# Expert-weight streaming in the MoE phase: transfers split into parts with their own semaphores, bounded DMAs in flight, and regrouped TensorE waits

A Trainium2 kernel in raw Bass, reviewed for correctness before it was run.

## The reference

~~~python
import jax, jax.numpy as jnp
from jax import lax
import numpy as np
D_MODEL = 1024
BATCH = 1
SEQ = 512
DEPTH = 1
D_MIX = D_MODEL
M_HEADS = 4
M_HEAD_DIM = 128
D_MLSTM = M_HEADS * M_HEAD_DIM
D_GMLP = D_MIX - D_MLSTM
G_GROUPS = 4
G_DIM = D_GMLP // G_GROUPS
CHUNK = 128
CONV_K = 4
N_EXPERTS = 32
TOP_K = 4
D_FF = D_MODEL
SWIGLU_LIMIT = 7.0
SWIGLU_ALPHA = 1.702
MOE_BLOCK = 128
EPS = 1e-6
PROJ_SIZES = (D_MLSTM, D_MLSTM, D_MLSTM, D_MLSTM, M_HEADS, M_HEADS, D_GMLP, D_GMLP)
D_PROJ = sum(PROJ_SIZES)
kernel_name = "hybrid_mlstm_gmlp_moe"
def rms_norm(x, gain):
    xf = x.astype(jnp.float32)
    y = xf * lax.rsqrt(jnp.mean(xf * xf, axis=-1, keepdims=True) + EPS)
    return (y * gain).astype(x.dtype)
def layer_norm(x, gain):
    xf = x.astype(jnp.float32)
    mu = jnp.mean(xf, axis=-1, keepdims=True)
    xc = xf - mu
    y = xc * lax.rsqrt(jnp.mean(xc * xc, axis=-1, keepdims=True) + EPS)
    return (y * gain).astype(x.dtype)
def causal_dwconv(x, w):
    S = x.shape[1]
    xp = jnp.pad(x, ((0, 0), (CONV_K - 1, 0), (0, 0)))
    y = xp[:, 0:S] * w[0]
    for j in range(1, CONV_K):
        y = y + xp[:, j:j + S] * w[j]
    return y
def mlstm_chunkwise(q, k, v, i_pre, f_pre):
    B, S, H, DH = q.shape
    nc = S // CHUNK
    out_dtype = q.dtype
    def chunks(t):
        return t.astype(jnp.float32).reshape(B, nc, CHUNK, H, DH).transpose(0, 3, 1, 2, 4)
    q = chunks(q)
    k = chunks(k) * (DH ** -0.5)
    v = chunks(v)
    log_i = i_pre.astype(jnp.float32).reshape(B, nc, CHUNK, H).transpose(0, 3, 1, 2)
    log_f = jax.nn.log_sigmoid(f_pre.astype(jnp.float32)).reshape(B, nc, CHUNK, H).transpose(0, 3, 1, 2)
    b = jnp.cumsum(log_f, axis=-1)
    b_last = b[..., -1]
    g = b_last[..., None] - b + log_i
    m_loc = jnp.max(g, axis=-1)
    w_loc = jnp.exp(g - m_loc[..., None])
    C_loc = jnp.einsum('bhcs,bhcsv,bhcsk->bhcvk', w_loc, v, k)
    n_loc = jnp.einsum('bhcs,bhcsk->bhck', w_loc, k)
    def step(carry, inp):
        C, n, m = carry
        Cl, nl, ml, bl = inp
        m_new = jnp.maximum(bl + m, ml)
        a = jnp.exp(bl + m - m_new)
        c = jnp.exp(ml - m_new)
        C_new = a[..., None, None] * C + c[..., None, None] * Cl
        n_new = a[..., None] * n + c[..., None] * nl
        return (C_new, n_new, m_new), (C, n, m)
    init = (jnp.zeros((B, H, DH, DH), jnp.float32),
            jnp.zeros((B, H, DH), jnp.float32),
            jnp.zeros((B, H), jnp.float32))
    xs = (jnp.moveaxis(C_loc, 2, 0), jnp.moveaxis(n_loc, 2, 0),
          jnp.moveaxis(m_loc, 2, 0), jnp.moveaxis(b_last, 2, 0))
    _, (C_prev, n_prev, m_prev) = lax.scan(step, init, xs)
    C_prev = jnp.moveaxis(C_prev, 0, 2)
    n_prev = jnp.moveaxis(n_prev, 0, 2)
    m_prev = jnp.moveaxis(m_prev, 0, 2)
    causal = jnp.tril(jnp.ones((CHUNK, CHUNK), dtype=bool))
    D = jnp.where(causal, b[..., :, None] - b[..., None, :] + log_i[..., None, :], -jnp.inf)
    a_inter = b + m_prev[..., None]
    m = jnp.maximum(a_inter, jnp.max(D, axis=-1))
    W = jnp.exp(D - m[..., None]) * jnp.einsum('bhctd,bhcsd->bhcts', q, k)
    inter = jnp.exp(a_inter - m)
    num = (jnp.einsum('bhcts,bhcsv->bhctv', W, v)
           + inter[..., None] * jnp.einsum('bhcvk,bhctk->bhctv', C_prev, q))
    den = jnp.sum(W, axis=-1) + inter * jnp.einsum('bhck,bhctk->bhct', n_prev, q)
    h = num / jnp.maximum(jnp.abs(den), jnp.exp(-m))[..., None]
    return h.transpose(0, 2, 3, 1, 4).reshape(B, S, H, DH).astype(out_dtype)
def spatial_gating(u, vg, ln_gain, w_spatial, b_spatial, out_gain):
    B, S, _ = u.shape
    nc = S // CHUNK
    u = jax.nn.gelu(u)
    vg = layer_norm(jax.nn.gelu(vg), ln_gain)
    vc = vg.reshape(B, nc, CHUNK, G_GROUPS, G_DIM)
    causal = jnp.tril(jnp.ones((CHUNK, CHUNK), dtype=bool))
    w = jnp.where(causal[None], w_spatial, 0.0)
    mixed = jnp.einsum('gts,bcsgd->bctgd', w, vc) + b_spatial.T[:, :, None]
    return rms_norm(u * mixed.reshape(B, S, D_GMLP), out_gain)
def hybrid_mixer(xn, w_in, conv_qk, b_igate, b_fgate, mlstm_norm_gain,
                 gmlp_ln_gain, w_spatial, b_spatial, gmlp_out_gain, w_out):
    B, S, _ = xn.shape
    proj = xn @ w_in
    splits = np.cumsum(PROJ_SIZES)[:-1].tolist()
    q, k, v, o, ig, fg, u, vg = jnp.split(proj, splits, axis=-1)
    qk = jax.nn.silu(causal_dwconv(jnp.concatenate([q, k], axis=-1), conv_qk))
    q, k = jnp.split(qk, 2, axis=-1)
    heads = lambda t: t.reshape(B, S, M_HEADS, M_HEAD_DIM)
    h = mlstm_chunkwise(heads(q), heads(k), heads(v), ig + b_igate, fg + b_fgate)
    h = layer_norm(h, mlstm_norm_gain)
    h_m = jax.nn.sigmoid(o) * h.reshape(B, S, D_MLSTM)
    h_g = spatial_gating(u, vg, gmlp_ln_gain, w_spatial, b_spatial, gmlp_out_gain)
    return jnp.concatenate([h_m, h_g], axis=-1) @ w_out
def moe_ffn(x, w_router, b_router, w_up, b_up, w_down, b_down):
    T, D = x.shape
    logits = (x @ w_router + b_router).astype(jnp.float32)
    top_logit, top_idx = lax.top_k(logits, TOP_K)
    gate = jax.nn.softmax(top_logit, axis=-1).astype(x.dtype)
    A = T * TOP_K
    flat_e = top_idx.reshape(A)
    flat_tok = jnp.arange(A, dtype=jnp.int32) // TOP_K
    flat_g = gate.reshape(A)
    order = jnp.argsort(flat_e)
    se, stok, sg = flat_e[order], flat_tok[order], flat_g[order]
    counts = jnp.bincount(flat_e, length=N_EXPERTS)
    padded = (counts + MOE_BLOCK - 1) // MOE_BLOCK * MOE_BLOCK
    start = jnp.cumsum(counts) - counts
    pend = jnp.cumsum(padded)
    pstart = pend - padded
    dest = pstart[se] + (jnp.arange(A) - start[se])
    n_blocks = -(-A // MOE_BLOCK) + N_EXPERTS
    nbuf = n_blocks * MOE_BLOCK
    tok_buf = jnp.zeros((nbuf,), jnp.int32).at[dest].set(stok)
    g_buf = jnp.zeros((nbuf,), x.dtype).at[dest].set(sg)
    block_e = jnp.minimum(jnp.searchsorted(pend, jnp.arange(n_blocks) * MOE_BLOCK, side='right'),
                          N_EXPERTS - 1)
    def block_fn(args):
        toks, g, e = args
        xb = x[toks]
        hb = xb @ w_up[e] + b_up[e]
        h_glu, h_lin = jnp.split(hb, 2, axis=-1)
        h_glu = jnp.minimum(h_glu, SWIGLU_LIMIT)
        h_lin = jnp.clip(h_lin, -SWIGLU_LIMIT, SWIGLU_LIMIT)
        act = h_glu * jax.nn.sigmoid(SWIGLU_ALPHA * h_glu) * (h_lin + 1.0)
        return (act @ w_down[e] + b_down[e]) * g[:, None]
    yb = lax.map(block_fn, (tok_buf.reshape(n_blocks, MOE_BLOCK),
                            g_buf.reshape(n_blocks, MOE_BLOCK), block_e))
    return jax.ops.segment_sum(yb.reshape(nbuf, D), tok_buf, num_segments=T)
def setup_inputs(seed: int = 0) -> dict:
    key = jax.random.key(seed)
    ks = jax.random.split(key, 24)
    nrm = lambda k, shape, s: jax.random.normal(k, shape, jnp.float32) * s
    L = DEPTH
    return {
        "x": nrm(ks[0], (BATCH, SEQ, D_MODEL), 1.0),
        "norm1_gain": 1.0 + nrm(ks[1], (L, D_MODEL), 0.05),
        "w_in": nrm(ks[2], (L, D_MODEL, D_PROJ), D_MODEL ** -0.5),
        "conv_qk": nrm(ks[3], (L, CONV_K, 2 * D_MLSTM), CONV_K ** -0.5),
        "b_igate": nrm(ks[4], (L, M_HEADS), 0.1),
        "b_fgate": jnp.linspace(3.0, 6.0, M_HEADS, dtype=jnp.float32)[None] + nrm(ks[5], (L, M_HEADS), 0.1),
        "mlstm_norm_gain": 1.0 + nrm(ks[6], (L, M_HEADS, M_HEAD_DIM), 0.05),
        "gmlp_ln_gain": 1.0 + nrm(ks[7], (L, D_GMLP), 0.05),
        "w_spatial": nrm(ks[8], (L, G_GROUPS, CHUNK, CHUNK), CHUNK ** -0.5),
        "b_spatial": 1.0 + nrm(ks[9], (L, G_GROUPS, CHUNK), 0.1),
        "gmlp_out_gain": 1.0 + nrm(ks[10], (L, D_GMLP), 0.05),
        "w_out": nrm(ks[11], (L, D_MIX, D_MODEL), D_MIX ** -0.5),
        "norm2_gain": 1.0 + nrm(ks[12], (L, D_MODEL), 0.05),
        "w_router": nrm(ks[13], (L, D_MODEL, N_EXPERTS), D_MODEL ** -0.5),
        "b_router": nrm(ks[14], (L, N_EXPERTS), 0.01),
        "w_up": nrm(ks[15], (L, N_EXPERTS, D_MODEL, 2 * D_FF), D_MODEL ** -0.5),
        "b_up": nrm(ks[16], (L, N_EXPERTS, 2 * D_FF), 0.02),
        "w_down": nrm(ks[17], (L, N_EXPERTS, D_FF, D_MODEL), D_FF ** -0.5),
        "b_down": nrm(ks[18], (L, N_EXPERTS, D_MODEL), 0.02),
        "final_gain": 1.0 + nrm(ks[19], (D_MODEL,), 0.05),
    }
def reference(x, norm1_gain, w_in, conv_qk, b_igate, b_fgate, mlstm_norm_gain, gmlp_ln_gain,
              w_spatial, b_spatial, gmlp_out_gain, w_out, norm2_gain, w_router, b_router,
              w_up, b_up, w_down, b_down, final_gain):
    B, S, D = x.shape
    h = x
    for l in range(DEPTH):
        xn = rms_norm(h, norm1_gain[l])
        h = h + hybrid_mixer(xn, w_in[l], conv_qk[l], b_igate[l], b_fgate[l], mlstm_norm_gain[l],
                             gmlp_ln_gain[l], w_spatial[l], b_spatial[l], gmlp_out_gain[l], w_out[l])
        hn = rms_norm(h, norm2_gain[l])
        h = h + moe_ffn(hn.reshape(B * S, D), w_router[l], b_router[l], w_up[l], b_up[l],
                        w_down[l], b_down[l]).reshape(B, S, D)
    return rms_norm(h, final_gain)
_drawn_inputs = setup_inputs
def setup_inputs(seed=0):
    import zlib
    import numpy as np
    out = dict(_drawn_inputs(seed))
    spreads = {}
    factors = {'b_igate': 64.0, 'b_up': 6.246, 'b_down': 7.218}
    for name, (base, spread) in spreads.items():
        noise = np.random.default_rng([zlib.crc32(name.encode()), seed]).standard_normal(out[name].shape)
        drawn = base * np.exp(spread * noise) if base else spread * noise
        out[name] = __import__('jax').numpy.asarray(drawn.astype(out[name].dtype))
    for name, factor in factors.items():
        out[name] = (out[name] * factor).astype(out[name].dtype)
    return out
~~~

## The kernel before

This version passed the check below.

Parts that the change does not touch are left out, as marked.

~~~python
import concourse.bass as bass
from concourse import mybir
from contextlib import ExitStack
f32 = mybir.dt.float32
i32 = mybir.dt.int32
u32 = mybir.dt.uint32
ALU = mybir.AluOpType
ACT = mybir.ActivationFunctionType
AXX = mybir.AxisListType.X
P = 128
T = 512
D = 1024
NT = T // P
NK = D // P
H = 4
HD = 128
DH = H * HD
NE = 32
TOPK = 4
BT = 32
NBMAX = T * TOPK // BT + NE
NROW = (T + BT) * H
QC = D // H
LIMIT = 7.0
ALPHA = 1.702
EPS = 1e-6
BIG = 3.0e38
def hybrid_layer(nc, x, norm1_gain, w_in, conv_qk, b_igate, b_fgate, mlstm_norm_gain, gmlp_ln_gain,
                 w_spatial, b_spatial, gmlp_out_gain, w_out, norm2_gain, w_router, b_router,
                 w_up, b_up, w_down, b_down, final_gain, out):
    ctx = ExitStack()
    with ctx:
        def sb(name, shape, dt=f32):
            return ctx.enter_context(nc.sbuf_tensor(name, shape, dt))
        def sem(name):
            return ctx.enter_context(nc.semaphore(name))
        def sems(name, n):
            return [sem(f"{name}{i}") for i in range(n)]
        hres = nc.dram_tensor("hres", (NROW, QC), f32, kind="Internal").ap()
        hsrow = nc.dram_tensor("hsrow", (NROW, QC), f32, kind="Internal").ap()
        WSZ = 24576
        W = [sb("W0", [P, WSZ]), sb("W1", [P, WSZ])]
        UPH = NK * 2 * 512
        def up_half(par, h):
            return W[par][:, UPH * h:UPH * (h + 1)].rearrange("p (k g c) -> p k g c", k=NK, g=2)
        def down(par):
            return W[par][:, 2 * UPH:3 * UPH].rearrange("p (k n) -> p k n", k=NK)
        ident = sb("ident", [P, P])
# ... lines 49 to 65 left out
        bias_up = [m(512), m(512)]
        bias_dn = [m(QC), m(QC)]
        off[0] = 0
        vaug = m(NT * H * 129).rearrange("p (c h d) -> p c h d", c=NT, h=H)
        wspT = m(DH)
        lng = m(DH)
        tri, maskneg = m(P), m(P)
        rowsT = m(60)
        bg = m(8)
        gf = m(32).rearrange("p (c n) -> p c n", c=NT)
        gtmp = m(16).rearrange("p (c h) -> p c h", c=NT)
        lf = m(16)
        rtok = m(16)
        tq = m(64).rearrange("p (q c h) -> p q c h", q=4, c=NT)
        st = m(64)
        R = W[1]
        xnT = R[:, 0:4096].rearrange("p (k t) -> p k t", k=NK)
        hcat = R[:, 0:4096].rearrange("p (c n) -> p c n", c=NT)
        qkpre = R[:, 4096:8216].rearrange("p (f t) -> p f t", f=8)
        WT = R[:, 4096:6144].rearrange("p (c n) -> p c n", c=NT)
        kw = R[:, 6144:7680].rearrange("p (c n) -> p c n", c=3)
        logits = R[:, 7680:7808].rearrange("p (c n) -> p c n", c=NT)
        qkT = R[:, 8216:12312].rearrange("p (f t) -> p f t", f=8)
        osig = R[:, 12312:14360].rearrange("p (c n) -> p c n", c=NT)
        sigtmp = R[:, 12312:13336].rearrange("p (b n) -> p b n", b=2)
        ug = R[:, 14360:16408].rearrange("p (c n) -> p c n", c=NT)
        vg = R[:, 16408:18456].rearrange("p (c n) -> p c n", c=NT)
        G = R[:, 18456:24576]
        xin = G[:, 0:4096].rearrange("p (c n) -> p c n", c=NT)
        cm = [G[0:H, 768 * i:768 * (i + 1)].rearrange("p (c t) -> p c t", c=NT) for i in range(2)]
        Q = G[0:H, 1536:3584].rearrange("p (q c t) -> p q c t", q=4, c=NT)
        bT = G[0:H, 3584:4096].rearrange("p (c t) -> p c t", c=NT)
        mp = G[0:H, 4096:4101]
        Ml = G[0:H, 4104:4108]
        AT = G[:, 0:1024].rearrange("p (b n) -> p b n", b=2)
        ND = G[:, 1024:1540].rearrange("p (h d) -> p h d", h=H)
        Cst = G[:, 1540:2056].rearrange("p (h d) -> p h d", h=H)
        hnT = G[:, 2572:4620].rearrange("p (b k t) -> p b k t", b=2, k=NK)
        negM = G[0:H, 4620:5132].rearrange("p (c t) -> p c t", c=NT)
        wr = G[:, 5136:5392].rearrange("p (k n) -> p k n", k=NK)
        rb = G[:, 5392:5424]
        wg = G[:, 5424:5488].rearrange("p (k n) -> p k n", k=NK)
        sel = G[0:H, 5608:6120].rearrange("p (h t) -> p h t", h=H)
        grp = [W[0][:, 4096 * i:4096 * (i + 1)].rearrange("p (k n) -> p k n", k=NK) for i in range(6)]
        QG, KG, VG, VGG, UG, OG = 4, 5, 0, 1, 2, 3
        wo = W[0][:, 2 * UPH:3 * UPH].rearrange("p (k n) -> p k n", k=NK)
        S = W[0][:, UPH:2 * UPH]
        xres = S[:, 0:4096].rearrange("p (c n) -> p c n", c=NT)
        HT = S[:, 4096:6144].rearrange("p (b k t) -> p b k t", b=2, k=NK)
        HS = S[:, 6144:8192].rearrange("p (b n) -> p b n", b=2)
        vsqj = G[:, 2056:2568]
        sq1k = R[:, 16408:17432]
        wsp_src = ug[:, 0, :].rearrange("p (g s) -> p g s", g=H)
        rows_src = ug[0:60, 1, 0:P]
        st_f = W[0][:, 9216:9220]
        off[0] = 8216
        def r(n):
            off[0] += n
            return R[:, off[0] - n:off[0]]
        v8 = r(32).rearrange("p (c n) -> p c n", c=NT)
        i8 = r(32).bitcast(u32).rearrange("p (c n) -> p c n", c=NT)
        idxf = r(16).rearrange("p (c k) -> p c k", c=NT)
        gate = r(16).rearrange("p (c k) -> p c k", c=NT)
        gsum = r(4)
        grec = r(4)
        OH = r(512).rearrange("p (c k e) -> p c k e", c=NT, k=TOPK)
        OHD = r(512).rearrange("p (c k e) -> p c k e", c=NT, k=TOPK)
        Mk = r(128).rearrange("p (c e) -> p c e", c=NT)
        pos = r(128).rearrange("p (c e) -> p c e", c=NT)
        iota_i = r(96).bitcast(i32)
        iota_f = r(96)
        tokm_i = r(4).bitcast(i32)
        tokm = r(4)
        part_i = r(4).bitcast(i32)
        partf = r(4)
        ones = r(128)
        stri = r(128)
        tre = r(36)
        cnt = r(8)
        cnt_i = cnt.bitcast(i32)
        nbb = r(128)
        bbs = r(36)
        dest = r(16)
        lo, hi = r(16), r(16)
        Ue = r(2048).rearrange("p (a j t) -> p a j t", a=16, j=H)
        Gv = r(3072).rearrange("p (a w g) -> p a w g", a=16, w=2)
        rowf = r(96)
        zrow = r(256)
        B = [ctx.enter_context(nc.psum_tensor(f"B{i}", [P, 512], f32)) for i in range(8)]
        s_x = sems("s_x", NT)
        s_rows, s_wg, s_small, s_wsp, s_wr = sem("s_rows"), sem("s_wg"), sem("s_small"), sem("s_wsp"), sem("s_wr")
        s_grp = sems("s_grp", 6)
        s_wo, s_xres = sem("s_wo"), sem("s_xres")
        s_const = sem("s_const")
        s_xsq, s_xs, s_xT, s_xTe = sem("s_xsq"), sem("s_xs"), sem("s_xT"), sem("s_xTe")
        s_rT, s_rTe = sem("s_rT"), sem("s_rTe")
        s_gates, s_gneg, s_gln, s_lf = sem("s_gates"), sem("s_gneg"), sem("s_gln"), sem("s_lf")
        s_btok, s_rtok, s_rbT, s_q, s_tq, s_tqe = (sem("s_btok"), sem("s_rtok"), sem("s_rbT"), sem("s_q"),
                                                  sem("s_tq"), sem("s_tqe"))
        s_proj, s_pev = sem("s_proj"), sem("s_pev")
        s_conv, s_sig, s_qk = sem("s_conv"), sem("s_sig"), sem("s_qk")
        s_vnm, s_vsq, s_vh = sem("s_vnm"), sem("s_vsq"), sem("s_vh")
        s_wspT, s_wspe, s_wspm = sem("s_wspT"), sem("s_wspe"), sem("s_wspm")
        s_sp, s_hg, s_hsq, s_hgr = sem("s_sp"), sem("s_hg"), sem("s_hsq"), sem("s_hgr")
        s_nm, s_s, s_k = sem("s_nm"), sem("s_s"), sem("s_k")
        s_at, s_e, s_wt, s_kw = sem("s_at"), sem("s_e"), sem("s_wt"), sem("s_kw")
        s_p, s_nd = sem("s_p"), sem("s_nd")
        s_xc, s_lsq, s_hm = sem("s_xc"), sem("s_lsq"), sem("s_hm")
        s_hT, s_hTe, s_out, s_h, s_h2, s_hs = (sem("s_hT"), sem("s_hTe"), sem("s_out"), sem("s_h"), sem("s_h2"),
                                              sem("s_hs"))
        s_nT, s_nTe, s_lg, s_lge = sem("s_nT"), sem("s_nTe"), sem("s_lg"), sem("s_lge")
        s_rowst = sems("s_rowst", NT)
        s_trash = sem("s_trash")
        s_z = sem("s_z")
        s_rc, s_v8, s_ex = sem("s_rc"), sem("s_v8"), sem("s_ex")
        s_mk, s_cnt, s_nbb, s_bb, s_tab0, s_ug, s_tabs, s_tab = (sem("s_mk"), sem("s_cnt"), sem("s_nbb"), sem("s_bb"),
                                                                sem("s_tab0"), sem("s_ug"), sem("s_tabs"), sem("s_tab"))
        s_up = [sems(f"s_up{par}_", 2) for par in range(2)]
        s_dn = sems("s_dn", 2)
        s_bias = sems("s_bias", 2)
        s_eused, s_bused = sem("s_eused"), sem("s_bused")
        m_xg, m_xp, m_xT = sem("m_xg"), sem("m_xp"), sem("m_xT")
        m_u = sems("m_u", 2)
        m_z, m_gl, m_sg, m_lc, m_t, m_act = (sems(n, 2) for n in ("m_z", "m_gl", "m_sg", "m_lc", "m_t", "m_act"))
        m_A, m_aT = sems("m_A", 2), sems("m_aT", 2)
        m_y, m_yb, m_ys, m_sc, m_is, m_ig = sem("m_y"), sem("m_yb"), sem("m_ys"), sem("m_sc"), sem("m_is"), sem("m_ig")
        m_sd = sem("m_sd")
        f_in = sems("f_in", NT)
        f_gain, f_sq, f_out = sem("f_gain"), sem("f_sq"), sem("f_out")
        f_ready, f_y, f_r = sem("f_ready"), sem("f_y"), sem("f_r")
        s_xr, s_vr, s_hsr, s_lr, s_hr = sem("s_xr"), sem("s_vr"), sem("s_hsr"), sem("s_lr"), sem("s_hr")
        ch = {n: sem(f"chain_{n}") for n in ("dve", "pool", "act")}
        def chained(eng, name):
            n = [0]
            def link(ins):
                n[0] += 1
                ins.then_inc(ch[name], 1)
                eng.wait_ge(ch[name], n[0])
            return link
        def wcols(c0):
            return w_in[0, :, c0:c0 + 512].rearrange("(k p) n -> p k n", p=P)
        def load_up(eng, par, h, e):
            src = w_up[0, e].rearrange("e (k p) (g h c) -> (e p) g h k c", p=P, g=2, h=2)
            for g in range(2):
                eng.dma_start(up_half(par, h)[:, :, g, :], src[:, g, h]).then_inc(s_up[par][h], 16)
        def load_down(eng, par, e):
            eng.dma_start(down(par), w_down[0, e].rearrange("e (k p) n -> (e p) k n", p=P)).then_inc(s_dn[par], 16)
        def load_bias(eng, par, e):
            up = b_up[0, e].rearrange("e (a j c) -> (e j) a c", j=H, c=128)
            dn = b_down[0, e].rearrange("e (j c) -> (e j) c", j=H)
            for j in range(H):
                eng.dma_start(bias_up[par][BT * j:BT * (j + 1), :].rearrange("p (a c) -> p a c", c=128),
                              up[j:j + 1].broadcast_to([BT, 4, 128])).then_inc(s_bias[par], 16)
                eng.dma_start(bias_dn[par][BT * j:BT * (j + 1), :],
                              dn[j:j + 1].broadcast_to([BT, QC])).then_inc(s_bias[par], 16)
        NBIAS = 2 * H * 16
        block = ctx.enter_context(nc.Block())
        @block.sync
        def _(sp):
            for c in range(NT):
                sp.dma_start(xin[:, c, :], x[0, P * c:P * (c + 1), :]).then_inc(s_x[c], 16)
            for slot, c0 in ((QG, 0), (KG, 512), (VG, 1024), (VGG, 2568), (UG, 2056), (OG, 1536)):
                sp.dma_start(grp[slot], wcols(c0)).then_inc(s_grp[slot], 16)
            sp.wait_ge(s_proj, 8)
            sp.dma_start(wo, w_out[0].rearrange("(k p) n -> p k n", p=P)).then_inc(s_wo, 16)
            sp.wait_ge(s_proj, 16)
            load_up(sp, 0, 0, slice(0, 1))
            sp.wait_ge(s_proj, 24)
            for c in range(NT):
                sp.dma_start(xres[:, c, :], x[0, P * c:P * (c + 1), :]).then_inc(s_xres, 16)
            for c in range(NT):
                sp.wait_ge(s_hs, c + 1)
                rows = slice(P * H * c, P * H * (c + 1))
                sp.dma_start(hres[rows, :].rearrange("(p j) n -> p (j n)", j=H), xres[:, c, :]).then_inc(s_rowst[c], 16)
                sp.dma_start(hsrow[rows, :].rearrange("(p j) n -> p (j n)", j=H), HS[:, c % 2, :])\
                    .then_inc(s_rowst[c], 16)
            sp.wait_ge(s_out, 2 * NT)
            load_down(sp, 0, slice(0, 1))
            for c in range(NT):
                sp.wait_ge(s_rowst[c], 32)
            sp.wait_ge(s_lge, NT)
            load_up(sp, 0, 1, slice(0, 1))
            load_bias(sp, 0, slice(0, 1))
            load_bias(sp, 1, slice(1, 2))
            sp.wait_ge(s_tab, 1)
            sp.wait_ge(s_trash, 32)
            load_up(sp, 1, 0, slice(1, 2))
            load_up(sp, 1, 1, slice(1, 2))
            load_down(sp, 1, slice(1, 2))
            with sp.Fori(1, NE // 2) as i:
                for par in range(2):
                    sp.wait_ge(s_bused, 2 * i + (par - 1))
                    sp.wait_ge(s_eused, 2 * i + (par - 1))
                    e = bass.ts(2 * i + par, 1)
                    load_up(sp, par, 0, e)
                    load_up(sp, par, 1, e)
                    load_down(sp, par, e)
                    load_bias(sp, par, e)
            sp.wait_ge(s_eused, NE - 1)
            sp.dma_start(W[0][:, 4096:5120], final_gain.rearrange("(a n) -> a n", a=1).broadcast_to([P, D]))\
                .then_inc(f_gain, 16)
            sp.wait_ge(f_ready, 1)
            for c in range(NT):
                rows = slice(P * H * c, P * H * (c + 1))
                sp.dma_start(W[0][:, D * c:D * (c + 1)], hres[rows, :].rearrange("(p j) n -> p (j n)", j=H))\
                    .then_inc(f_in[c], 16)
            for c in range(NT):
                sp.wait_ge(f_y, c + 1)
                sp.dma_start(out[0, P * c:P * (c + 1), :], W[0][:, D * c:D * (c + 1)]).then_inc(f_out, 16)
            sp.wait_ge(f_out, 16 * NT)
        @block.gpsimd
        def _(pool):
            link = chained(pool, "pool")
            link(pool.memset(half[:], -0.5))
            link(pool.memset(ident[:], 0.0))
            pool.affine_select(out=ident[:], in_=ident[:], compare_op=ALU.not_equal, fill=1.0, base=0,
                               pattern=[[-1, P]], channel_multiplier=1).then_inc(s_const, 1)
            link(pool.memset(tri, 1.0))
            pool.affine_select(out=tri, in_=tri, compare_op=ALU.is_ge, fill=0.0, base=0,
                               pattern=[[1, P]], channel_multiplier=-1).then_inc(s_const, 1)
            link(pool.memset(maskneg, 0.0))
            pool.affine_select(out=maskneg, in_=maskneg, compare_op=ALU.is_ge, fill=-BIG, base=0,
                               pattern=[[1, P]], channel_multiplier=-1).then_inc(s_const, 1)
            link(pool.memset(sel, 0.0))
            pool.affine_select(out=sel, in_=sel, compare_op=ALU.not_equal, fill=1.0, base=0,
                               pattern=[[-1, H], [0, P]], channel_multiplier=1).then_inc(s_const, 1)
            def rstd(col, n, done):
                link(pool.tensor_scalar(col, col, 1.0 / n, EPS, ALU.mult, ALU.add))
                pool.tensor_tensor(col, col, half[:, 0:col.shape[1]], ALU.pow).then_inc(done, 1)
            for c in range(NT):
                pool.wait_ge(s_xsq, c + 1)
                rstd(st[:, c:c + 1], D, s_xr)
            pool.wait_ge(s_wspe, 1)
            pool.affine_select(out=wspT.rearrange("p (g t) -> p g t", g=H), in_=wspT.rearrange("p (g t) -> p g t", g=H),
                               compare_op=ALU.is_ge, fill=0.0, base=0,
                               pattern=[[0, H], [1, P]], channel_multiplier=-1).then_inc(s_wspm, 1)
            for c in range(NT):
                pool.wait_ge(s_vsq, c + 1)
                rstd(st[:, 16 + c:17 + c], DH, s_vr)
            for c in range(NT):
                pool.wait_ge(s_hsq, c + 1)
                rstd(st[:, 20 + c:21 + c], DH, s_hsr)
            for c in range(NT):
                pool.wait_ge(s_lsq, H * (c + 1))
                rstd(st[:, 24:28], HD, s_lr)
                if c >= 1:
                    pool.wait_ge(s_h2, c)
                    rstd(st[:, 39 + c:40 + c], D, s_hr)
            pool.wait_ge(s_p, NT * H)
            pool.wait_ge(s_hm, NT)
            pool.wait_ge(s_hgr, NT)
            pool.iota(iota_i, pattern=[[1, NBMAX]], base=0, channel_multiplier=0).then_inc(s_rc, 1)
            pool.iota(tokm_i, pattern=[[P, NT]], base=-T, channel_multiplier=1).then_inc(s_rc, 1)
            pool.iota(part_i[:, 0:1], pattern=[[0, 1]], base=0, channel_multiplier=1).then_inc(s_rc, 1)
            pool.memset(ones, 1.0).then_inc(s_rc, 1)
            pool.memset(zrow, 0.0).then_inc(s_rc, 1)
            link(pool.memset(stri, 1.0))
            pool.affine_select(out=stri, in_=stri, compare_op=ALU.is_gt, fill=0.0, base=0,
                               pattern=[[1, P]], channel_multiplier=-1).then_inc(s_rc, 1)
            link(pool.memset(tre, 1.0))
            pool.affine_select(out=tre, in_=tre, compare_op=ALU.is_gt, fill=0.0, base=0,
                               pattern=[[1, 36]], channel_multiplier=-1).then_inc(s_rc, 1)
            pool.wait_ge(s_h2, NT)
            rstd(st[:, 43:44], D, s_hr)
            pool.wait_ge(s_rc, 7)
            for buf in (hres, hsrow):
                pool.dma_start(buf[T * H:NROW, :], zrow).then_inc(s_trash, 16)
            for c in range(NT):
                pool.wait_ge(s_rowst[c], 32)
            pool.wait_ge(s_trash, 32)
            pool.wait_ge(s_tab, 1)
            total = pool.value_load(base_tab[0:1, NE:NE + 1], min_val=NE, max_val=NBMAX - 1)
            def gather(g):
                pool.tensor_copy(idx_g[:], idx_tab[:, bass.ts(g, 1)]).then_inc(m_ig, 1)
                pool.wait_ge(m_ig, g + 1)
                pool.nop(nofuse=True)
                pool.indirect_dma_start(out=xg, out_offset=None, in_=hsrow,
                                        in_offset=bass.IndirectOffsetOnAxis(ap=idx_g[:, 0:1], axis=0))\
                    .then_inc(m_xg, 16)
            def scatter(g):
                pool.tensor_copy(idx_s[:], idx_tab[:, bass.ts(g, 1)]).then_inc(m_is, 1)
                pool.wait_ge(m_is, g + 1)
                pool.wait_ge(m_ys, g + 1)
                pool.nop(nofuse=True)
                pool.indirect_dma_start(out=hres, out_offset=bass.IndirectOffsetOnAxis(ap=idx_s[:, 0:1], axis=0),
                                        in_=ysb, in_offset=None, compute_op=ALU.add).then_inc(m_sc, 16)
            gather(0)
            pool.wait_ge(m_xp, 1)
            gather(1)
            scatter(0)
            with pool.Fori(1, total) as g:
                pool.wait_ge(m_xp, g + 1)
                pool.nop(nofuse=True)
                gather(g + 1)
                pool.wait_ge(m_sc, 16 * g)
                pool.nop(nofuse=True)
                scatter(g)
            pool.wait_ge(m_sc, 16 * total)
            pool.nop(nofuse=True)
            pool.wait_ge(m_xg, 16 * total + 16)
            pool.nop(nofuse=True)
            pool.memset(idx_s[:], 0).then_inc(f_ready, 1)
            for c in range(NT):
                pool.wait_ge(f_sq, c + 1)
                rstd(st_f[:, c:c + 1], D, f_r)
        @block.scalar
        def _(act):
            link = chained(act, "act")
            rows = rows_src
            act.dma_start(rows[0:8, :], norm1_gain[0].rearrange("(k p) -> k p", p=P)).then_inc(s_rows, 16)
            act.dma_start(rows[8:12, :], mlstm_norm_gain[0]).then_inc(s_rows, 16)
            act.dma_start(rows[12:16, :], gmlp_out_gain[0].rearrange("(k p) -> k p", p=P)).then_inc(s_rows, 16)
            act.dma_start(rows[16:24, :], norm2_gain[0].rearrange("(k p) -> k p", p=P)).then_inc(s_rows, 16)
            act.dma_start(rows[24:56, :], conv_qk[0].rearrange("j (f p) -> (j f) p", p=P)).then_inc(s_rows, 16)
# ... lines 380 to 428 left out
            def squares_gating(c):
                act.wait_ge(s_hg, c + 1)
                act.wait_ge(*((s_hsq, c) if c >= 1 else (s_vsq, NT)))
                act.activation(vsqj, hcat[:, c, DH:D], ACT.Square, accum_out=st[:, 20 + c:21 + c]).then_inc(s_hsq, 1)
            def exps(c):
# ... lines 434 to 440 left out
            def squares_heads(c):
                act.wait_ge(s_xc, c + 1)
                act.wait_ge(*((s_lsq, H * c) if c >= 1 else (s_hsq, NT)))
                for h in range(H):
                    act.activation(vsqj[:, HD * h:HD * (h + 1)], hcat[:, c, HD * h:HD * (h + 1)], ACT.Square,
# ... lines 446 to 476 left out
        def _(dve):
            link = chained(dve, "dve")
            V = nc.vector
# ... lines 480 to 505 left out
            def conv(f):
                dve.wait_ge(s_pev, f + 1)
                for j in range(4):
                    w = rowsT[:, 24 + 8 * j + f:25 + 8 * j + f]
                    if j == 0:
                        ins = V.tensor_scalar(qkT[:, f, :], qkpre[:, f, 0:T], w, None, ALU.mult)
                    else:
                        ins = V.scalar_tensor_tensor(qkT[:, f, :], qkpre[:, f, j:j + T], w, qkT[:, f, :],
                                                     ALU.mult, ALU.add)
# ... lines 515 to 517 left out
            def silu(f):
                dve.wait_ge(s_sig, f + 1)
                V.scalar_tensor_tensor(qkT[:, f, :], qkT[:, f, :], 1.0 if f < 4 else HD ** -0.5,
                                       sigtmp[:, f % 2, :], ALU.mult, ALU.mult).then_inc(s_qk, 1)
            def gates_rows():
# ... lines 523 to 590 left out
            def numerators(c):
                if c >= 1:
                    dve.wait_ge(s_hm, c)
                for h in range(H):
                    dve.wait_ge(s_p, H * c + h + 1)
                    b = B[3 + h % 2]
                    if c == 0:
                        V.tensor_copy(Cst[:, h, :], b[:, 258:387])
                        V.tensor_copy(ND[:, h, :], b[:, 0:129]).then_inc(s_nd, 1)
                    else:
                        if c < NT - 1:
                            V.scalar_tensor_tensor(Cst[:, h, :], Cst[:, h, :], tq[:, 2, c, h:h + 1], b[:, 258:387],
# ... lines 603 to 617 left out
            def heads_gate(c):
                dve.wait_ge(s_lr, c + 1)
                for h in range(H):
                    s = slice(HD * h, HD * (h + 1))
                    ins = V.scalar_tensor_tensor(hcat[:, c, s], hcat[:, c, s], st[:, 24 + h:25 + h], osig[:, c, s],
                                                 ALU.mult, ALU.mult)
# ... lines 624 to 630 left out
            def residual(c):
                for n in range(2):
                    dve.wait_ge(s_out, 2 * c + n + 1)
                    if c == 0 and n == 0:
                        dve.wait_ge(s_xres, 16 * NT)
                    s = slice(512 * n, 512 * (n + 1))
                    V.tensor_tensor(xres[:, c, s], B[5 + n][:], xres[:, c, s], ALU.add).then_inc(s_h, 1)
            def second_norm(c):
# ... lines 639 to 771 left out
        def _(pe):
# ... lines 773 to 823 left out
            for g in range(H):
                ins = nc.tensor.transpose(B[4][:, P * g:P * (g + 1)], wsp_src[:, g, :], ident[:])
            ins.then_inc(s_wspT, 1)
            for c in range(NT):
                tokens(12 + c, c, VGG)
            for c in range(NT):
                tokens(16 + c, c, UG)
            for c in range(NT):
                tokens(20 + c, c, OG)
            pe.wait_ge(s_wspm, 1)
            for c in range(NT):
                pe.wait_ge(s_vh, c + 1)
                if c >= 2:
                    pe.wait_ge(s_hg, c - 1)
                for g in range(H):
                    ins = mm(B[6 + c % 2][:, P * g:P * (g + 1)], wspT[:, P * g:P * (g + 1)], vg[:, c, P * g:P * (g + 1)],
                             start=True, stop=True)
                ins.then_inc(s_sp, 1)
            def chunk_products(c):
                t = slice(P * c, P * (c + 1))
                if c >= 1:
                    pe.wait_ge(s_at, c)
                for h in range(H):
                    ins = mm(B[0][:, P * h:P * (h + 1)], sel[:, h, :], negM[:, c, :], start=True, stop=True)
                ins.then_inc(s_nm, 1)
                if c >= 1:
                    pe.wait_ge(s_wt, c)
                for h in range(H):
                    ins = mm(B[1][:, P * h:P * (h + 1)], qkT[:, H + h, t], qkT[:, h, t], start=True, stop=True)
                ins.then_inc(s_s, 1)
                if c < NT - 1:
                    if c >= 1:
                        pe.wait_ge(s_kw, H * c)
                    for h in range(H):
                        ins = nc.tensor.transpose(B[2][:, P * h:P * (h + 1)], qkT[:, H + h, t], ident[:])
                    ins.then_inc(s_k, 1)
            def chunk_heads(c):
                pe.wait_ge(s_wt, c + 1)
                if c < NT - 1:
                    pe.wait_ge(s_kw, H * (c + 1))
                for h in range(H):
                    i = H * c + h
                    if i >= 2:
                        pe.wait_ge(s_nd, i - 1)
                    b = B[3 + h % 2]
                    ins = mm(b[:, 0:129], WT[:, c, P * h:P * (h + 1)], vaug[:, c, h, :], start=True, stop=True)
                    if c >= 1:
                        ins = mm(b[:, 129:258], qkT[:, h, P * c:P * (c + 1)], Cst[:, h, :], start=True, stop=True)
                    if c < NT - 1:
                        ins = mm(b[:, 258:387], kw[:, c, HD * h:HD * (h + 1)], vaug[:, c, h, :], start=True, stop=True)
                    ins.then_inc(s_p, 1)
            def transposes(src, done, c, hf, before):
                if before:
                    pe.wait_ge(*before)
                for k in range(4):
                    ins = nc.tensor.transpose(B[7][:, P * k:P * (k + 1)], src[:, P * (4 * hf + k):P * (4 * hf + k + 1)], ident[:])
                ins.then_inc(done, 1)
            pe.wait_ge(s_pev, 24)
            pe.wait_ge(s_qk, 8)
            chunk_products(0)
            for it in range(NT + 2):
                if it + 1 < NT:
                    chunk_products(it + 1)
                if it < NT:
                    chunk_heads(it)
                if 1 <= it <= NT:
                    c = it - 1
                    pe.wait_ge(s_hm, c + 1)
                    pe.wait_ge(s_hgr, c + 1)
                    transposes(hcat[:, c, :], s_hT, c, 0, (s_lge, c - 1) if c >= 2 else None)
                    transposes(hcat[:, c, :], s_hT, c, 1, (s_hTe, 2 * c + 1))
                    pe.wait_ge(s_hTe, 2 * c + 2)
                    pe.wait_ge(s_wo, 16)
                    for n in range(2):
                        if c >= 1:
                            pe.wait_ge(s_h, 2 * (c - 1) + n + 1)
                        for k in range(NK):
                            ins = mm(B[5 + n][:], HT[:, c % 2, k, :], wo[:, k, 512 * n:512 * (n + 1)],
                                     start=(k == 0), stop=(k == NK - 1))
                        ins.then_inc(s_out, 1)
                if it >= 2:
                    c = it - 2
                    pe.wait_ge(s_hs, c + 1)
                    transposes(HS[:, c % 2, :], s_nT, c, 0, (s_lge, c) if c == NT - 1 else None)
                    transposes(HS[:, c % 2, :], s_nT, c, 1, (s_nTe, 2 * c + 1))
                    pe.wait_ge(s_nTe, 2 * c + 2)
                    pe.wait_ge(s_wr, 16)
                    for k in range(NK):
                        ins = mm(B[7][:, 0:NE], hnT[:, c % 2, k, :], wr[:, k, :], start=(k == 0), stop=(k == NK - 1))
                    ins.then_inc(s_lg, 1)
            pe.wait_ge(s_mk, 1)
            pe.wait_ge(s_rc, 7)
            for c in range(NT):
                mm(B[0][0:NE, 0:1], Mk[:, c, :], ones[:, 0:1], start=(c == 0), stop=(c == NT - 1))
            for c in range(NT):
                for d in range(c + 1):
                    ins = mm(B[2][:, NE * c:NE * (c + 1)], stri if d == c else ones, Mk[:, d, :],
                             start=(d == 0), stop=(d == c))
            ins.then_inc(s_cnt, 1)
            pe.wait_ge(s_nbb, 1)
            mm(B[1][:, 0:NE + 1], nbb[0:NE, :], tre[0:NE, 0:NE + 1], start=True, stop=True).then_inc(s_bb, 1)
            pe.wait_ge(s_ug, 1)
            for a in range(NT * TOPK):
                ins = mm(B[3][:, 0:2 * NBMAX], Ue[:, a].rearrange("p j t -> p (j t)"),
                         Gv[:, a].rearrange("p w g -> p (w g)"), start=(a == 0), stop=(a == NT * TOPK - 1))
            ins.then_inc(s_tabs, 1)
            def transpose_block(g):
                pe.wait_ge(m_xg, 16 * g + 16)
                for h in range(2):
                    ins = nc.tensor.transpose(B[2][:, P * h:P * (h + 1)], xg[:, P * h:P * (h + 1)], ident[:])
                ins.then_inc(m_xp, 1)
            pe.wait_ge(s_tab, 1)
            transpose_block(0)
            with pe.Fori(0, NE // 2) as i:
                for par in range(2):
                    first = pe.value_load(base_tab[0:1, bass.ts(2 * i + par, 1)], min_val=0, max_val=NBMAX - 2)
                    last = pe.value_load(base_tab[0:1, bass.ts(2 * i + par + 1, 1)], min_val=1, max_val=NBMAX - 1)
                    with pe.Fori(first, last) as g:
                        pe.wait_ge(m_xT, g + 1)
                        for h in range(2):
                            pe.wait_ge(s_up[par][h], 32 * i + 32)
                            w = up_half(par, h)
                            for k in range(NK):
                                o = P * (k % 2) + BT * (k // 2)
                                for j in range(H):
                                    ins = mm(B[h][BT * j:BT * (j + 1), 0:256].rearrange("p (g c) -> p g c", g=2),
                                             xT[:, o:o + BT], w[:, k, :, P * j:P * (j + 1)],
                                             start=(k == 0), stop=(k == NK - 1))
                            ins.then_inc(m_u[h], 1)
                        transpose_block(g + 1)
                        pe.wait_ge(s_dn[par], 16 * i + 16)
                        for h in range(2):
                            pe.wait_ge(m_act[h], g + 1)
                            nc.tensor.transpose(B[3 + h][:, 0:P], z[h][:, 128:256], ident[:]).then_inc(m_A[h], 1)
                            pe.wait_ge(m_aT[h], g + 1)
                            for q in range(H):
                                for j in range(H):
                                    ins = mm(B[5][BT * j:BT * (j + 1), 0:QC], aT[h][:, BT * q:BT * (q + 1)],
                                             down(par)[:, H * h + q, QC * j:QC * (j + 1)],
                                             start=(h == 0 and q == 0), stop=(h == 1 and q == H - 1))
                        ins.then_inc(m_y, 1)
                    mm(B[6][0:BT, 0:2], ident[:, 0:BT], ident[:, 0:2], start=True, stop=True).then_inc(s_eused, 1)
_INS = ["x", "norm1_gain", "w_in", "conv_qk", "b_igate", "b_fgate", "mlstm_norm_gain", "gmlp_ln_gain",
        "w_spatial", "b_spatial", "gmlp_out_gain", "w_out", "norm2_gain", "w_router", "b_router",
        "w_up", "b_up", "w_down", "b_down", "final_gain"]
_OUTS = [((1, T, D), "float32")]
def kernel(**inputs):
    import numpy as _np
    import concourse.bacc as _bacc
    from concourse import mybir as _mybir
    from concourse.bass_utils import run_bass_kernel_spmd as _run
    nc = _bacc.Bacc("TRN2", target_bir_lowering=False, num_devices=1)
    arrays, args = {}, []
    for name in _INS:
        a = _np.ascontiguousarray(inputs[name])
        arrays[f"in_{name}_dram"] = a
        args.append(nc.dram_tensor(f"in_{name}_dram", a.shape, _mybir.dt.from_np(a.dtype), kind="ExternalInput").ap())
    for i, (shape, dtype) in enumerate(_OUTS):
        dt = _mybir.dt.from_np(_np.dtype(dtype))
        args.append(nc.dram_tensor(f"out_{i}_dram", shape, dt, kind="ExternalOutput").ap())
    hybrid_layer(nc, *args)
    r = _run(nc, [arrays], core_ids=[0])
    return r.results[0]["out_0_dram"]
~~~

## The change

Each expert's weights arrive as three thirds (two up-projection halves and the down projection), and each third is now moved as two DMAs with a dedicated semaphore per buffer parity, third and part. From the second expert on, within an expert the sync queue issues each transfer from the third on only once the transfer two places earlier has landed, so weight transfers run a bounded distance ahead and arrive roughly in the order of use. TensorE waits for both up halves once per expert instead of in every block, and waits for both parts of the down projection before the second product.

~~~diff
--- before.py
+++ after.py
@@ -179,10 +179,9 @@
         s_z = sem("s_z")
         s_rc, s_v8, s_ex = sem("s_rc"), sem("s_v8"), sem("s_ex")
         s_mk, s_cnt, s_nbb, s_bb, s_tab0, s_ug, s_tabs, s_tab = (sem("s_mk"), sem("s_cnt"), sem("s_nbb"), sem("s_bb"),
                                                                 sem("s_tab0"), sem("s_ug"), sem("s_tabs"), sem("s_tab"))
-        s_up = [sems(f"s_up{par}_", 2) for par in range(2)]
-        s_dn = sems("s_dn", 2)
+        s_w = [[sems(f"s_w{par}_{third}_", 2) for third in range(3)] for par in range(2)]
         s_bias = sems("s_bias", 2)
         s_eused, s_bused = sem("s_eused"), sem("s_bused")
         m_xg, m_xp, m_xT = sem("m_xg"), sem("m_xp"), sem("m_xT")
         m_u = sems("m_u", 2)
@@ -203,14 +202,20 @@
                 eng.wait_ge(ch[name], n[0])
             return link
         def wcols(c0):
             return w_in[0, :, c0:c0 + 512].rearrange("(k p) n -> p k n", p=P)
-        def load_up(eng, par, h, e):
+        def load_up(eng, par, h, e, part):
             src = w_up[0, e].rearrange("e (k p) (g h c) -> (e p) g h k c", p=P, g=2, h=2)
-            for g in range(2):
-                eng.dma_start(up_half(par, h)[:, :, g, :], src[:, g, h]).then_inc(s_up[par][h], 16)
-        def load_down(eng, par, e):
-            eng.dma_start(down(par), w_down[0, e].rearrange("e (k p) n -> (e p) k n", p=P)).then_inc(s_dn[par], 16)
+            eng.dma_start(up_half(par, h)[:, :, part, :], src[:, part, h]).then_inc(s_w[par][h][part], 16)
+        def load_down(eng, par, e, part):
+            ks = slice(4 * part, 4 * part + 4)
+            src = w_down[0, e].rearrange("e (k p) n -> (e p) k n", p=P)
+            eng.dma_start(down(par)[:, ks, :], src[:, ks]).then_inc(s_w[par][2][part], 16)
+        NPART = 2
+        AHEAD = 2
+        def load_all(eng, par, h_or_down, e):
+            for part in range(NPART):
+                load_down(eng, par, e, part) if h_or_down == 2 else load_up(eng, par, h_or_down, e, part)
         def load_bias(eng, par, e):
             up = b_up[0, e].rearrange("e (a j c) -> (e j) a c", j=H, c=128)
             dn = b_down[0, e].rearrange("e (j c) -> (e j) c", j=H)
             for j in range(H):
@@ -228,9 +233,9 @@
                 sp.dma_start(grp[slot], wcols(c0)).then_inc(s_grp[slot], 16)
             sp.wait_ge(s_proj, 8)
             sp.dma_start(wo, w_out[0].rearrange("(k p) n -> p k n", p=P)).then_inc(s_wo, 16)
             sp.wait_ge(s_proj, 16)
-            load_up(sp, 0, 0, slice(0, 1))
+            load_all(sp, 0, 0, slice(0, 1))
             sp.wait_ge(s_proj, 24)
             for c in range(NT):
                 sp.dma_start(xres[:, c, :], x[0, P * c:P * (c + 1), :]).then_inc(s_xres, 16)
             for c in range(NT):
@@ -239,28 +244,34 @@
                 sp.dma_start(hres[rows, :].rearrange("(p j) n -> p (j n)", j=H), xres[:, c, :]).then_inc(s_rowst[c], 16)
                 sp.dma_start(hsrow[rows, :].rearrange("(p j) n -> p (j n)", j=H), HS[:, c % 2, :])\
                     .then_inc(s_rowst[c], 16)
             sp.wait_ge(s_out, 2 * NT)
-            load_down(sp, 0, slice(0, 1))
+            load_all(sp, 0, 2, slice(0, 1))
             for c in range(NT):
                 sp.wait_ge(s_rowst[c], 32)
             sp.wait_ge(s_lge, NT)
-            load_up(sp, 0, 1, slice(0, 1))
+            load_all(sp, 0, 1, slice(0, 1))
             load_bias(sp, 0, slice(0, 1))
             load_bias(sp, 1, slice(1, 2))
             sp.wait_ge(s_tab, 1)
             sp.wait_ge(s_trash, 32)
-            load_up(sp, 1, 0, slice(1, 2))
-            load_up(sp, 1, 1, slice(1, 2))
-            load_down(sp, 1, slice(1, 2))
+            for n in range(3 * NPART):
+                third, part = divmod(n, NPART)
+                if n >= AHEAD:
+                    t, q = divmod(n - AHEAD, NPART)
+                    sp.wait_ge(s_w[1][t][q], 16)
+                load_down(sp, 1, slice(1, 2), part) if third == 2 else load_up(sp, 1, third, slice(1, 2), part)
             with sp.Fori(1, NE // 2) as i:
                 for par in range(2):
                     sp.wait_ge(s_bused, 2 * i + (par - 1))
                     sp.wait_ge(s_eused, 2 * i + (par - 1))
                     e = bass.ts(2 * i + par, 1)
-                    load_up(sp, par, 0, e)
-                    load_up(sp, par, 1, e)
-                    load_down(sp, par, e)
+                    for n in range(3 * NPART):
+                        third, part = divmod(n, NPART)
+                        if n >= AHEAD:
+                            t, q = divmod(n - AHEAD, NPART)
+                            sp.wait_ge(s_w[par][t][q], 16 * i + 16)
+                        load_down(sp, par, e, part) if third == 2 else load_up(sp, par, third, e, part)
                     load_bias(sp, par, e)
             sp.wait_ge(s_eused, NE - 1)
             sp.dma_start(W[0][:, 4096:5120], final_gain.rearrange("(a n) -> a n", a=1).broadcast_to([P, D]))\
                 .then_inc(f_gain, 16)
@@ -937,12 +948,14 @@
             with pe.Fori(0, NE // 2) as i:
                 for par in range(2):
                     first = pe.value_load(base_tab[0:1, bass.ts(2 * i + par, 1)], min_val=0, max_val=NBMAX - 2)
                     last = pe.value_load(base_tab[0:1, bass.ts(2 * i + par + 1, 1)], min_val=1, max_val=NBMAX - 1)
+                    for part in range(NPART):
+                        pe.wait_ge(s_w[par][0][part], 16 * i + 16)
+                        pe.wait_ge(s_w[par][1][part], 16 * i + 16)
                     with pe.Fori(first, last) as g:
                         pe.wait_ge(m_xT, g + 1)
                         for h in range(2):
-                            pe.wait_ge(s_up[par][h], 32 * i + 32)
                             w = up_half(par, h)
                             for k in range(NK):
                                 o = P * (k % 2) + BT * (k // 2)
                                 for j in range(H):
@@ -950,9 +963,10 @@
                                              xT[:, o:o + BT], w[:, k, :, P * j:P * (j + 1)],
                                              start=(k == 0), stop=(k == NK - 1))
                             ins.then_inc(m_u[h], 1)
                         transpose_block(g + 1)
-                        pe.wait_ge(s_dn[par], 16 * i + 16)
+                        for part in range(NPART):
+                            pe.wait_ge(s_w[par][2][part], 16 * i + 16)
                         for h in range(2):
                             pe.wait_ge(m_act[h], g + 1)
                             nc.tensor.transpose(B[3 + h][:, 0:P], z[h][:, 128:256], ident[:]).then_inc(m_A[h], 1)
                             pe.wait_ge(m_aT[h], g + 1)
~~~

## The check

The check is the build for the chip, then a run in the instruction-level simulator with its race detector on. The run must end, and the outputs must be finite and agree with the reference within bounds. The ways it can end:

A. it passes
B. a data race: two accesses to the same memory (SBUF, PSUM or DRAM) that nothing orders, a PSUM bank conflict among them
C. a semaphore race: a wait that different increments can meet, or an increment or clear that is not ordered with a wait and can change what the wait sees
D. deadlock or hang: instructions wait on each other for ever, whether the build finds the cycle, the simulator stops, or the run times out
E. NaN or inf turns up in an output or on the way
F. wrong values: finite, but they differ from the reference by more than the check allows
G. a read of memory that was never written or still holds another tile's data, or an access out of bounds
H. the build refuses the kernel: no space, an operand or instruction that the hardware rules do not allow, or a check of the builder such as low-precision accumulation
I. the chip stops the program with an error

## The review, before the run

**Semaphore counts.** Each `s_w[par][third][part]` receives 16 once per expert of that parity.
- Expert 0 comes from three `load_all(sp, 0, ...)` calls, for thirds 0, 2 and 1, which leave all six parity-0 semaphores at 16.
- Expert 1 comes from the unrolled six-step loop, which leaves the parity-1 semaphores at 16.
- The `Fori(1, NE // 2)` body loads expert 2i+par, so trip i ends at 16·(i+1). At i=1 that is 32, which matches `16 * i + 16` on both the sync engine and TensorE.
- TensorE at i=0 asks for 16. The last trip, i=15, asks for 256. No count is short or over.

**Throttle.** `divmod(n - AHEAD, NPART)` with n=2..5 gives (0,0), (0,1), (1,0), (1,1). Each was issued earlier in the same expert, so the sync engine never waits for a transfer it has yet to issue. In the prologue the target is 16, and parity 1 starts from 0. These waits depend only on DMA completion, so they add no cycle.

**One semaphore, two DMAs in flight.** Where a wait asks for less than the full sum, a second DMA on one semaphore must not start before the first is known to have landed. The two down parts are not waited on by the sync engine, but TensorE waits on both inside the block loop. The `s_eused` matmul follows, and the next load of that parity sits behind `sp.wait_ge(s_eused, 2 * i + (par - 1))`. For expert 2 that means `s_eused >= 1`, so expert 0 is finished. No increment from a later expert can satisfy an earlier wait.

**Experts with no rows.** The down wait is inside `pe.Fori(first, last)`. The bounds `min_val=NE` on the total and `min_val=1` on `last` show that the table gives every expert at least one block. The version before relied on the same property.

**Buffer reuse.** Writes to `W[par]` keep the same gates: `s_proj`, `s_out`, `s_rowst`, `s_lge`, `s_tab`, `s_trash`, then `s_eused`. The final-phase overwrite of `W[0]` follows `s_eused >= NE - 1`. By then TensorE has waited on all six parts of expert 30.

**Hoisted waits.** TensorE now waits on both up halves before its block loop. It is one in-order queue, so the wait covers all blocks of that expert. `s_tab` before the outer loop already works this way. Half 1 no longer overlaps the half-0 matmuls of the first block. This cannot deadlock, because expert e's up loads depend on `s_bused` and `s_eused` reaching e-1, which concerns experts up to e-2, and not on any `m_u` of expert e. In the loop, bias loads still follow the weights and, past the `s_bused` and `s_eused` waits, need only DMA progress.

**Shapes.** `up_half(par, h)[:, :, part, :]` is [128, 8, 512], and `src[:, part, h]` matches it. These are the old g=0 and g=1 transfers. For the down projection, `ks` is 0:4 then 4:8 of `NK`=8, so both sides are [128, 4, 1024] and the union is the old transfer. The dynamic `e` is still applied before the rearrange, and `w_up` already used static indexing after it.

**Build limits.** Six weight semaphores become twelve, and the visible list rises from 144 to about 150. The Trainium skill's overview gives 256 per NeuronCore. The sync loop gains two dynamic DMAs and a few register-valued waits, which is modest. All visible users of `s_up` and `s_dn` were converted. The omitted ACT and DVE sections have no reason to name them, since every weight load and weight read is in the shown sync and TensorE code.

**Numerics and PSUM.** Matmul order, start/stop flags and banks are unchanged, and no uninitialised read is added.

The least trusted place is the regrouped TensorE wait pair around the block loop. It stands because every expert runs at least one block and because `s_eused` closes the reuse cycle.

Chances: A 91%, B 2%, C 1.5%, D 1%, E 0.5%, F 1%, G 0.5%, H 2%, I 0.5%.

Forecast: A.

## The result

The version passed the check.

## An earlier try

An earlier version of this change failed with a semaphore race:

~~~text
SemaphoreRace: SP (I-122) waits for semaphore $190 s_up1_0 >= 16, which can be met by SP (I-118) (incremented it to 16) and also by SP (I-120) (incremented it to 48): on hardware the wait may pass after either.
~~~

From that version to this one:

~~~diff
--- before.py
+++ after.py
@@ -174,20 +174,19 @@
         s_hT, s_hTe, s_out, s_h, s_h2, s_hs = (sem("s_hT"), sem("s_hTe"), sem("s_out"), sem("s_h"), sem("s_h2"),
                                               sem("s_hs"))
         s_nT, s_nTe, s_lg, s_lge = sem("s_nT"), sem("s_nTe"), sem("s_lg"), sem("s_lge")
         s_rowst = sems("s_rowst", NT)
         s_trash = sem("s_trash")
         s_z = sem("s_z")
         s_rc, s_v8, s_ex = sem("s_rc"), sem("s_v8"), sem("s_ex")
         s_mk, s_cnt, s_nbb, s_bb, s_tab0, s_ug, s_tabs, s_tab = (sem("s_mk"), sem("s_cnt"), sem("s_nbb"), sem("s_bb"),
                                                                 sem("s_tab0"), sem("s_ug"), sem("s_tabs"), sem("s_tab"))
-        s_up = [sems(f"s_up{par}_", 2) for par in range(2)]
-        s_dn = sems("s_dn", 2)
+        s_w = [[sems(f"s_w{par}_{third}_", 2) for third in range(3)] for par in range(2)]
         s_bias = sems("s_bias", 2)
         s_eused, s_bused = sem("s_eused"), sem("s_bused")
         m_xg, m_xp, m_xT = sem("m_xg"), sem("m_xp"), sem("m_xT")
         m_u = sems("m_u", 2)
         m_z, m_gl, m_sg, m_lc, m_t, m_act = (sems(n, 2) for n in ("m_z", "m_gl", "m_sg", "m_lc", "m_t", "m_act"))
         m_A, m_aT = sems("m_A", 2), sems("m_aT", 2)
         m_y, m_yb, m_ys, m_sc, m_is, m_ig = sem("m_y"), sem("m_yb"), sem("m_ys"), sem("m_sc"), sem("m_is"), sem("m_ig")
         m_sd = sem("m_sd")
         f_in = sems("f_in", NT)
@@ -199,27 +198,26 @@
             n = [0]
             def link(ins):
                 n[0] += 1
                 ins.then_inc(ch[name], 1)
                 eng.wait_ge(ch[name], n[0])
             return link
         def wcols(c0):
             return w_in[0, :, c0:c0 + 512].rearrange("(k p) n -> p k n", p=P)
         def load_up(eng, par, h, e, part):
-            g, ks = part // 2, slice(4 * (part % 2), 4 * (part % 2) + 4)
             src = w_up[0, e].rearrange("e (k p) (g h c) -> (e p) g h k c", p=P, g=2, h=2)
-            eng.dma_start(up_half(par, h)[:, ks, g, :], src[:, g, h, ks]).then_inc(s_up[par][h], 16)
+            eng.dma_start(up_half(par, h)[:, :, part, :], src[:, part, h]).then_inc(s_w[par][h][part], 16)
         def load_down(eng, par, e, part):
-            ks = slice(2 * part, 2 * part + 2)
+            ks = slice(4 * part, 4 * part + 4)
             src = w_down[0, e].rearrange("e (k p) n -> (e p) k n", p=P)
-            eng.dma_start(down(par)[:, ks, :], src[:, ks]).then_inc(s_dn[par], 16)
-        NPART = 4
-        AHEAD = 3
+            eng.dma_start(down(par)[:, ks, :], src[:, ks]).then_inc(s_w[par][2][part], 16)
+        NPART = 2
+        AHEAD = 2
         def load_all(eng, par, h_or_down, e):
             for part in range(NPART):
                 load_down(eng, par, e, part) if h_or_down == 2 else load_up(eng, par, h_or_down, e, part)
         def load_bias(eng, par, e):
             up = b_up[0, e].rearrange("e (a j c) -> (e j) a c", j=H, c=128)
             dn = b_down[0, e].rearrange("e (j c) -> (e j) c", j=H)
             for j in range(H):
                 eng.dma_start(bias_up[par][BT * j:BT * (j + 1), :].rearrange("p (a c) -> p a c", c=128),
                               up[j:j + 1].broadcast_to([BT, 4, 128])).then_inc(s_bias[par], 16)
@@ -250,35 +248,34 @@
             load_all(sp, 0, 2, slice(0, 1))
             for c in range(NT):
                 sp.wait_ge(s_rowst[c], 32)
             sp.wait_ge(s_lge, NT)
             load_all(sp, 0, 1, slice(0, 1))
             load_bias(sp, 0, slice(0, 1))
             load_bias(sp, 1, slice(1, 2))
             sp.wait_ge(s_tab, 1)
             sp.wait_ge(s_trash, 32)
-            thirds = [[s_up[par][0], s_up[par][1], s_dn[par]] for par in range(2)]
             for n in range(3 * NPART):
                 third, part = divmod(n, NPART)
                 if n >= AHEAD:
                     t, q = divmod(n - AHEAD, NPART)
-                    sp.wait_ge(thirds[1][t], 16 * (q + 1))
+                    sp.wait_ge(s_w[1][t][q], 16)
                 load_down(sp, 1, slice(1, 2), part) if third == 2 else load_up(sp, 1, third, slice(1, 2), part)
             with sp.Fori(1, NE // 2) as i:
                 for par in range(2):
                     sp.wait_ge(s_bused, 2 * i + (par - 1))
                     sp.wait_ge(s_eused, 2 * i + (par - 1))
                     e = bass.ts(2 * i + par, 1)
                     for n in range(3 * NPART):
                         third, part = divmod(n, NPART)
                         if n >= AHEAD:
                             t, q = divmod(n - AHEAD, NPART)
-                            sp.wait_ge(thirds[par][t], 64 * i + 16 * (q + 1))
+                            sp.wait_ge(s_w[par][t][q], 16 * i + 16)
                         load_down(sp, par, e, part) if third == 2 else load_up(sp, par, third, e, part)
                     load_bias(sp, par, e)
             sp.wait_ge(s_eused, NE - 1)
             sp.dma_start(W[0][:, 4096:5120], final_gain.rearrange("(a n) -> a n", a=1).broadcast_to([P, D]))\
                 .then_inc(f_gain, 16)
             sp.wait_ge(f_ready, 1)
             for c in range(NT):
                 rows = slice(P * H * c, P * H * (c + 1))
                 sp.dma_start(W[0][:, D * c:D * (c + 1)], hres[rows, :].rearrange("(p j) n -> p (j n)", j=H))\
@@ -946,32 +943,35 @@
                 for h in range(2):
                     ins = nc.tensor.transpose(B[2][:, P * h:P * (h + 1)], xg[:, P * h:P * (h + 1)], ident[:])
                 ins.then_inc(m_xp, 1)
             pe.wait_ge(s_tab, 1)
             transpose_block(0)
             with pe.Fori(0, NE // 2) as i:
                 for par in range(2):
                     first = pe.value_load(base_tab[0:1, bass.ts(2 * i + par, 1)], min_val=0, max_val=NBMAX - 2)
                     last = pe.value_load(base_tab[0:1, bass.ts(2 * i + par + 1, 1)], min_val=1, max_val=NBMAX - 1)
+                    for part in range(NPART):
+                        pe.wait_ge(s_w[par][0][part], 16 * i + 16)
+                        pe.wait_ge(s_w[par][1][part], 16 * i + 16)
                     with pe.Fori(first, last) as g:
                         pe.wait_ge(m_xT, g + 1)
                         for h in range(2):
-                            pe.wait_ge(s_up[par][h], 64 * i + 64)
                             w = up_half(par, h)
                             for k in range(NK):
                                 o = P * (k % 2) + BT * (k // 2)
                                 for j in range(H):
                                     ins = mm(B[h][BT * j:BT * (j + 1), 0:256].rearrange("p (g c) -> p g c", g=2),
                                              xT[:, o:o + BT], w[:, k, :, P * j:P * (j + 1)],
                                              start=(k == 0), stop=(k == NK - 1))
                             ins.then_inc(m_u[h], 1)
                         transpose_block(g + 1)
-                        pe.wait_ge(s_dn[par], 64 * i + 64)
+                        for part in range(NPART):
+                            pe.wait_ge(s_w[par][2][part], 16 * i + 16)
                         for h in range(2):
                             pe.wait_ge(m_act[h], g + 1)
                             nc.tensor.transpose(B[3 + h][:, 0:P], z[h][:, 128:256], ident[:]).then_inc(m_A[h], 1)
                             pe.wait_ge(m_aT[h], g + 1)
                             for q in range(H):
                                 for j in range(H):
                                     ins = mm(B[5][BT * j:BT * (j + 1), 0:QC], aT[h][:, BT * q:BT * (q + 1)],
                                              down(par)[:, H * h + q, QC * j:QC * (j + 1)],
                                              start=(h == 0 and q == 0), stop=(h == 1 and q == H - 1))
~~~

## Why

**The semaphore owner.** The riskiest place is the sync-engine throttle, which waits for one transfer while a later one is already in flight. The earlier try decides this.

There `NPART` was 4, `AHEAD` was 3, and all four parts of a third raised one semaphore. At n=3 of the expert-1 prologue the wait was `s_up[1][0] >= 16`. Parts 0, 1 and 2 had all been issued, and together they take the semaphore to 48, which matches the message: "incremented it to 16" and "incremented it to 48". A part that lands early can lift the count to 16 before part 0 is complete. The Trainium skill's DMA page says the same of two DMAs in flight on one semaphore.

Now `.then_inc(s_w[par][h][part], 16)` gives each part its own semaphore, so only one transfer can satisfy `sp.wait_ge(s_w[1][t][q], 16)`. By the same logic, two parts and `AHEAD = 2` on a shared semaphore would still race at n=2. That was not run. Sharing in itself was harmless in the passing version before: its TensorE waits asked for the full `32 * i + 32`, which needs both DMAs.

**The next expert on the same semaphore.** Expert e raises each semaphore of its parity again, two experts later than the previous rise. The order is:
- TensorE waits for all six parts of expert e-2.
- It then posts `s_eused`.
- The sync engine issues expert e only after `sp.wait_ge(s_eused, 2 * i + (par - 1))`.

At i=1, par=0 the threshold is 1, so expert 0 is finished. The two down parts rest on this chain within the loop, because the throttle never reaches them: n=5 waits on part (1,1). The same chain protects the bytes of `W[par]`.

**The counts.** One part adds 16 per expert, so `16 * i + 16` is exact on both engines, from 16 at i=0 on TensorE and 32 at i=1 on the sync engine to 256 at i=15. Had TensorE kept `32 * i + 32`, it would hang. Its wait stands before the block loop of expert 0. The increment from 16 to 32 comes from the sync trip i=1, behind `s_eused >= 1`, which TensorE posts after that loop. Not run.

**The hoisted up waits.** They stand before `with pe.Fori(first, last) as g:` and cover every block, since TensorE starts its matmuls in program order. Apart from the prologue's gates and DMA completions, expert e's loads wait only for experts up to e-2, so no cycle closes. Waiting on part 0 only could leave the other half of `g` or of `ks` unordered. Not run.

**The data moved.** The up parts are the old g=0 and g=1 transfers. The down parts take k 0:4 and 4:8. Matmul order and flags did not change.

**Not settled.** The two versions differ in part count, `AHEAD`, semaphores and wait placement at once, so the pass isolates none of these; the tool message supplies the cause. The down wait is still inside the block loop. The lines that build the block table are left out, and one run's routing does not prove that every expert always has a block.

## On a chip

The race detector, which refused the shared count, raised nothing against the separate semaphores, and the Trainium skill's DMA page says the full 16 means that all data has landed, so the ordering should carry over to a chip. Whether the bounded queue of 2 MiB parts is faster, and what it costs that half 1 no longer arrives under the half-0 matmuls, rests on nothing shown. An expert with no block remains open for other inputs, as the code shown does not exclude it.

## The review in hindsight

The forecast was right. The deciding step was the section "One semaphore, two DMAs in flight", which checked that no increment from a later expert can satisfy an earlier wait and carried the down parts through `s_eused`. The earlier try waited for a partial count with several DMAs in flight on one semaphore, inside one expert; the opening line of "Semaphore counts" excludes that here.

Two steps were weaker than they read. "The bounds `min_val=NE` on the total and `min_val=1` on `last` show that the table gives every expert at least one block" claims too much. These are declared bounds on loaded values; a total of at least 32 does not give each expert a block.

"Build limits" set about 150 semaphores against 256 and implied ample room. The earlier message numbers `s_up1_0` as $190, and it is the 91st semaphore in the visible list. If numbers run consecutively from 100, which is an inference, the last of 150 is $249 and only six remain. The review did not have that message, but it also left open whether all 256 are free to a kernel.

## What to carry to other kernels

When a transfer is split into parts and something waits for a part before the whole, give each part in flight its own semaphore. A wait on a count shared by transfers that are in flight together must ask for their full sum; a partial sum can be met before the intended part has landed. Then check reuse: the next increment of each semaphore must be ordered after the consumer's wait on the previous one, or come only once the previous one is known to have landed, including for parts that the issuing engine never waits on itself.
